# A change to a kernel

A Trainium2 kernel in Tile. Each change is traced through the code before it is run; then its result is given, and at the end why.

## The inputs

From the reference program:

~~~python
D_MODEL = 1024
BATCH = 1
SEQ = 256
DEPTH = 2
MEM_LEN = 256
LRU_WIDTH = D_MODEL // 2
LRU_BLOCKS = 8
LRU_BLOCK_DIM = LRU_WIDTH // LRU_BLOCKS
LRU_CONV = 4
LRU_C = 8.0
NSA_HEADS = 8
NSA_KV_HEADS = 2
HEAD_DIM = 64
CMP_LEN = 32
CMP_STRIDE = 16
CMP_HIDDEN = 128
SEL_BLOCK = 64
SEL_TOP = 16
WINDOW = 512
NSA_QBLOCK = 64
ROPE_THETA = 500000.0
ROT_DIM = HEAD_DIM // 4
SC_WIDTH = D_MODEL
SC_CONV = 3
XA_HEADS = 4
XA_HEAD_DIM = D_MODEL // XA_HEADS
N_GROUPS = 4
EXPERTS_PER_GROUP = 4
N_EXPERTS = N_GROUPS * EXPERTS_PER_GROUP
TOP_K = 2
D_EXPERT = D_MODEL // 2
EPS = 1e-6
NEG = -1e30
FORCE = 1e9
N_EVEN = (DEPTH + 1) // 2
N_ODD = DEPTH // 2
MIX_WIDTH = LRU_WIDTH + NSA_HEADS * HEAD_DIM
EVEN_SPLITS = (LRU_WIDTH, LRU_WIDTH, NSA_HEADS * HEAD_DIM) + (NSA_KV_HEADS * HEAD_DIM,) * 6 + (NSA_HEADS * 3,)
EVEN_PROJ = int(sum(EVEN_SPLITS))
EVEN_OFFSETS = tuple(int(o) for o in np.cumsum(EVEN_SPLITS)[:-1])
kernel_name = 'hybrid_rglru_nsa_shortconv_hmoe'
~~~

The reference program's inputs, by name, type and shape:

~~~text
x: float32 [1, 256, 1024]
mem: float32 [1, 256, 1024]
positions: int32 [1, 256]
norm_mix: float32 [2, 1024]
norm_xattn: float32 [2, 1024]
norm_mem: float32 [2, 1024]
norm_ffn: float32 [2, 1024]
norm_final: float32 [1024]
even_w_in: float32 [1, 1024, 2328]
even_w_out: float32 [1, 1024, 1024]
lru_conv_w: float32 [1, 4, 512]
lru_conv_b: float32 [1, 512]
lru_w_r: float32 [1, 8, 64, 64]
lru_b_r: float32 [1, 512]
lru_w_i: float32 [1, 8, 64, 64]
lru_b_i: float32 [1, 512]
lru_lambda: float32 [1, 512]
nsa_cmp_pos_k: float32 [1, 32, 64]
nsa_cmp_w1_k: float32 [1, 2048, 128]
nsa_cmp_w2_k: float32 [1, 128, 64]
nsa_cmp_pos_v: float32 [1, 32, 64]
nsa_cmp_w1_v: float32 [1, 2048, 128]
nsa_cmp_w2_v: float32 [1, 128, 64]
odd_w_in: float32 [1, 1024, 3072]
odd_conv_w: float32 [1, 3, 1024]
odd_w_out: float32 [1, 1024, 1024]
xa_wq: float32 [2, 1024, 1024]
xa_wk: float32 [2, 1024, 1024]
xa_wv: float32 [2, 1024, 1024]
xa_wo: float32 [2, 1024, 1024]
moe_w_group: float32 [2, 1024, 4]
moe_b_group: float32 [2, 4]
moe_w_expert: float32 [2, 1024, 16]
moe_b_expert: float32 [2, 16]
moe_w_gate: float32 [2, 16, 1024, 512]
moe_w_up: float32 [2, 16, 1024, 512]
moe_w_down: float32 [2, 16, 512, 1024]
~~~

## The kernel

This version passes the check below. Parts that the changes do not touch are left out, as marked.

~~~python
from contextlib import ExitStack, nullcontext
import numpy as np
import concourse.bass as bass
import concourse.tile as tile
from concourse import mybir
from concourse._compat import with_exitstack
F32 = mybir.dt.float32
F32R = mybir.dt.float32r
BF16 = mybir.dt.bfloat16
F16 = mybir.dt.float16
I32 = mybir.dt.int32
AF = mybir.ActivationFunctionType
ALU = mybir.AluOpType
AX = mybir.AxisListType
PSUM = bass.MemoryType.PSUM
D = 1024
T = 256
TT = 2
J = 8
NEG = -1e30
EPS = 1e-6
NE = 16
DE = 512
CAP = 64
NX = 7
SCALE = 1024.0
BREAK = 4
ROWS_PAIRS = 6
C_GELU = 0.7978845608028654
A_GELU = 0.044715
def bits(v, n):
    m, e = np.frexp(v)
    return float(np.ldexp(np.floor(np.ldexp(m, n)), int(e) - n))
def pieces(v, n, count):
    out = []
    for _ in range(count - 1):
        p = bits(v, n)
        out.append(p)
        v -= p
    out.append(float(np.float32(v)))
    return out
TWO_PI = pieces(6.283185307179586476925286766559, 10, 5)
INV_FREQ = [float(v) for v in (500000.0 ** (-np.arange(8) / 8.0)).astype(np.float32)]
@with_exitstack
def hybrid_trunk_kernel(ctx: ExitStack, tc: tile.TileContext, x, mem, positions, norm_mix, norm_xattn,
# ... lines 46 to 51 left out
    V, S, P, G = nc.vector, nc.scalar, nc.tensor, nc.gpsimd
    const = ctx.enter_context(tc.tile_pool(name="const", bufs=1))
    act8 = ctx.enter_context(tc.tile_pool(name="act8", bufs=4))
    kvp = ctx.enter_context(tc.tile_pool(name="kvp", bufs=1))
    spl = ctx.enter_context(tc.tile_pool(name="spl", bufs=3))
    sm = ctx.enter_context(tc.tile_pool(name="sm", bufs=2))
    wpool = ctx.enter_context(tc.tile_pool(name="wpool", bufs=6))
    psum = {t: ctx.enter_context(tc.tile_pool(name="ps" + t, bufs=n, space=PSUM))
            for t, n in (("A", 3), ("B", 2), ("C", 2), ("O", 1))}
    mctx = ExitStack()
    mix = mctx.enter_context(tc.tile_pool(name="mix", bufs=1))
    def bank(tag, name="ps"):
        return psum[tag].tile([128, 512], F32, tag=tag, name=name + tag)
    def busy(w, src, n, pinned=False):
        ps = bank("O", "busy")
        for _ in range(n):
            (mm if pinned else P.matmul)(ps[:, 0:src.free_size()], w, src, start=True, stop=True)
    def b8(name, dt=F32):
        return act8.tile([128, 2048], dt, tag="b8", name=name)
    def x8(shape, name, dt=F32):
        return extra.tile(shape, dt, tag="x", name=name)
    def first(n=4000):
        return tc.high_priority(offset=n)
    def mm(out, w, src, **how):
        tc.keep_in_program_order(P.matmul(out, w, src, **how))
    def behind(ins, other):
        tc.add_manual_dep(ins.ins, other.ins.name,
                          mybir.DependencyInfo(mybir.DependencyClass.NoSync, mybir.DependencyReason.DATA))
    def turn(out, src):
        tc.keep_in_program_order(P.transpose(out, src, ident))
    ones_b = const.tile([128, 128], BF16, name="ones_b")
    V.memset(ones_b, 1.0)
    busy(ones_b, ones_b[:, None, :].to_broadcast([128, 4, 128]), 16)
    h = const.tile([128, TT, D], F32, name="h")
    for tt in range(TT):
        nc.sync.dma_start(h[:, tt, :], x[0, tt * 128:(tt + 1) * 128, :])
    jp = mix.tile([128, 128], I32, name="jp")
    G.iota(jp, pattern=[[1, 128]], base=0, channel_multiplier=-1)
    ident = const.tile([128, 128], F32, name="ident")
    V.tensor_scalar(ident, jp, 0.0, None, op0=ALU.is_equal)
    ident_b = const.tile([128, 128], BF16, name="ident_b")
    V.tensor_copy(ident_b, ident)
    caus_b = mix.tile([128, 128], BF16, name="caus_b")
    V.tensor_scalar(caus_b, jp, 0.0, NEG, op0=ALU.is_gt, op1=ALU.mult)
    upper_b = const.tile([128, 128], BF16, name="upper_b")
    V.tensor_scalar(upper_b, jp, 0.0, None, op0=ALU.is_gt)
    iota64 = const.tile([128, CAP], F32, name="iota64")
    G.iota(iota64, pattern=[[1, CAP]], base=1, channel_multiplier=0, allow_small_or_imprecise_dtypes=True)
    earlier = const.tile([128, 4, 4], F32, name="earlier")
    G.iota(earlier, pattern=[[1, 4], [-1, 4]], base=0, channel_multiplier=0, allow_small_or_imprecise_dtypes=True)
    V.tensor_scalar(earlier, earlier, 0.0, None, op0=ALU.is_gt)
    cm_i = mix.tile([128, TT, 15], F32, name="cm_i")
    G.iota(cm_i, pattern=[[128, TT], [-16, 15]], base=-31, channel_multiplier=1,
           allow_small_or_imprecise_dtypes=True)
    cm01 = mix.tile([128, TT, 15], F32, name="cm01")
    V.tensor_scalar(cm01, cm_i, 0.0, None, op0=ALU.is_ge)
    cmneg = mix.tile([128, TT, 15], F32, name="cmneg")
    V.tensor_scalar(cmneg, cm_i, 0.0, NEG, op0=ALU.is_lt, op1=ALU.mult)
    four_id = const.tile([128, 32], F32, name="four_id")
# ... lines 111 to 113 left out
    mhalf = const.tile([128, 2], F32, name="mhalf")
    V.memset(mhalf, -0.5)
    side = const.tile([128, 2], F32, name="side")
    G.iota(side, pattern=[[127, 2]], base=-63, channel_multiplier=1, allow_small_or_imprecise_dtypes=True)
    V.tensor_scalar(side[:, 0:1], side[:, 0:1], 0.0, None, op0=ALU.is_le)
    V.tensor_scalar(side[:, 1:2], side[:, 1:2], 127.0, None, op0=ALU.is_gt)
    pnum = const.tile([128, 1], F32, name="pnum")
    G.iota(pnum, pattern=[[0, 1]], base=0, channel_multiplier=1, allow_small_or_imprecise_dtypes=True)
    dram = ctx.enter_context(tc.tile_pool(name="rows_of", bufs=1, space=bass.MemoryType.DRAM))
    Yd = [dram.tile([2 * T, D], F32, name=f"yd{l}") for l in range(2)]
    def clear_rows():
        z = mix.tile([128, D], F32, name="zero", tag="Pu", bufs=2)
        G.memset(z, 0.0)
        for l in range(2):
            for c in range(4):
                nc.gpsimd.dma_start(Yd[l][c * 128:(c + 1) * 128, :], z)
    gains = {}
    def load_gain(nm, src, l):
        t = const.tile([128, J], F32, name=f"{nm}{l}")
        nc.sync.dma_start(t, src[l].rearrange("(p j) -> p j", j=J))
        gains[nm, l] = t
    rows = mix.tile([104, 128], F32, name="rows")
# ... lines 136 to 150 left out
    def load_router(l, mp):
        t = mp.tile([128, J, 32], F32, name=f"wr{l}", tag="s2", bufs=3)
# ... lines 153 to 156 left out
        b = const.tile([128, 20], F32, name=f"rb{l}")
# ... lines 158 to 163 left out
    def square_sum(src, acc, eng, junk=None):
        if junk is None:
            junk = spl.tile([128, 512], BF16, name="junk" + eng, tag="hi" if eng == "S" else "lo")
        if eng == "S":
            S.activation(junk, src, AF.Square, accum_out=acc)
        else:
            V.scalar_tensor_tensor(junk, src, 1.0, src, op0=ALU.mult, op1=ALU.mult, accum_out=acc)
    def sumsq(src, engs="SV"):
        ss = sm.tile([128, 2, TT], F32, name="ss")
        for tt in range(TT):
            for half in range(2):
                square_sum(src[:, tt, half * 512:(half + 1) * 512], ss[:, half, tt:tt + 1], engs[half])
        return ss
    ss_of_h = []
    def h_add(tt, half, ps, ss=None):
        hs = h[:, tt, half * 512:(half + 1) * 512]
        V.tensor_add(hs, hs, ps)
        if ss is not None:
            square_sum(hs, ss[:, half, tt:tt + 1], "S", ps)
    def new_ss():
        ss = sm.tile([128, 2, TT], F32, name="ss2")
        ss_of_h.append(ss)
        return ss
    def rstd_of(ss, tt=None, rs=None, after=None):
        ms = sm.tile([128, TT], F32, name="ms")
        if rs is None:
            rs = sm.tile([128, TT], F32, name="rs")
        c = slice(0, TT) if tt is None else slice(tt, tt + 1)
        total = V.tensor_add(ms[:, c], ss[:, 0, c], ss[:, 1, c])
        if after is not None:
            behind(total, after)
        V.tensor_scalar(ms[:, c], ms[:, c], 1.0 / D, EPS, op0=ALU.mult, op1=ALU.add)
        G.tensor_tensor(rs[:, c], ms[:, c], mhalf[:, c], op=ALU.pow)
        return rs
    def halves(t):
        return [t[:, tt, :] for tt in range(TT)]
# ... lines 200 to 204 left out
        hi = b8(name + "h", F32R).rearrange("p (j t) -> p j t", j=J)
        lo = b8(name + "l", F32R).rearrange("p (j t) -> p j t", j=J)
# ... lines 207 to 218 left out
    def wtile(shape, name="w"):
        return wpool.tile(shape, F32, tag="w", name=name)
    def load_cols(w2d, c0, n, jlo, jn):
        t = wtile([128, jn, n])
        nc.sync.dma_start(t, w2d.rearrange("(p j) n -> p j n", j=J)[:, jlo:jlo + jn, c0:c0 + n])
        return t
    def load_blk(w2d, c0, n, klo, kn):
        t = wtile([128, kn, n])
        nc.sync.dma_start(t, w2d.rearrange("(k p) n -> p k n", p=128)[:, klo:klo + kn, c0:c0 + n])
        return t
    def split(t):
        a, n = t.shape[1], t.shape[2]
        hi = spl.tile([128, a, n], F32R, tag="hi", name="hi")
        lo = spl.tile([128, a, n], F32R, tag="lo", name="lo")
        S.copy(hi, t)
        V.tensor_sub(lo, t, hi.bitcast(F32))
        return hi, lo
    def unit_splits(t):
        if isinstance(t, list):
            return t
        n = t.shape[2]
        per = 1024 // n
        out = []
        for s0 in range(0, t.shape[1], per):
            hi, lo = split(t[:, s0:s0 + per, :])
            out += [(hi[:, jj], lo[:, jj]) for jj in range(per)]
        return out
    def proj_T(loads, xh, xl, ps):
        for load, k0 in loads:
            parts = unit_splits(load())
            for tt in range(TT):
                sl = slice(tt * 128, (tt + 1) * 128)
                for jj, (hi, lo) in enumerate(parts):
                    k = k0 + jj
                    P.matmul(ps[tt], xh[:, k, sl], hi, start=(k == 0), stop=False)
                    P.matmul(ps[tt], xh[:, k, sl], lo, start=False, stop=False)
                    P.matmul(ps[tt], xl[:, k, sl], hi, start=False, stop=(k == J - 1))
            yield
    def proj_F(loads, xh, xl, ps):
        for load, k0 in loads:
# ... lines 259 to 262 left out
            for js in groups:
                for b in range(nf // 2):
                    for low in range(2):
                        for f in (2 * b, 2 * b + 1):
                            o, fs = ps[b][:, f % 2, :], slice(f * 128, (f + 1) * 128)
                            for jj in js:
                                (hi, lo), k = parts[jj], k0 + jj
                                if low:
                                    P.matmul(o, lo[:, fs], xh[:, k, :], start=False, stop=(k == J - 1),
                                             skip_group_check=True)
                                else:
                                    P.matmul(o, hi[:, fs], xh[:, k, :], start=(k == 0 and f % 2 == 0), stop=False,
                                             skip_group_check=True)
                                    P.matmul(o, hi[:, fs], xl[:, k, :], start=False, stop=False,
                                             skip_group_check=True)
            yield
    def col_loads(w2d, c0, n=512):
        if n == 256:
            return [(lambda: load_cols(w2d, c0, n, 0, 8), 0)]
        return [(lambda j0=j0: load_cols(w2d, c0, n, j0, 4), j0) for j0 in (0, 4)]
    def blk_loads(w2d, c0):
        return [(lambda k0=k0: load_blk(w2d, c0, 512, k0, 4), k0) for k0 in (0, 4)]
    def gen_F(w2d, c0, n, xh, xl, use, loads=None):
        ps = [bank("A", "F").rearrange("p (f t) -> p f t", f=2) for _ in range(n // 256)]
        for last, _ in enumerate(proj_F(loads or col_loads(w2d, c0, n), xh, xl, ps)):
            if last == (0 if n == 256 else 1):
                for i, b in enumerate(ps):
                    use(i, b)
            yield
    def gen_T(loads, xh, xl, use):
        ps = [bank("A", "T") for _ in range(TT)]
        for last, _ in enumerate(proj_T(loads, xh, xl, ps)):
            if last == 1:
                for tt in range(TT):
                    use(tt, ps[tt])
            yield
    def run(gen, n=10 ** 6):
        for _ in range(n):
            if next(gen, 0) == 0:
                return
    kv_tiles = {}
    rs_mem = const.tile([128, TT], F32, name="rs_mem")
    def gen_kv(l):
        m = kvp.tile([128, 2048], F32, tag="VM", name=f"mem{l}").rearrange("p (t d) -> p t d", t=TT)
# ... lines 307 to 312 left out
        KT = kvp.tile([128, J, T], F32, tag="KT", name="KT")
        for half in range(2):
            def use(i, b):
                S.copy(KT[:, half * 4 + 2 * i:half * 4 + 2 * i + 2, :], b)
            yield from gen_F(xa_wk[l], half * 512, 512, mh, ml, use)
        VM = kvp.tile([128, TT, D], F32, tag="VM", name="VM")
        kv_tiles[l] = KT, VM
        for half in range(2):
            def use(tt, b):
                S.copy(VM[:, tt, half * 512:(half + 1) * 512], b)
            yield from gen_T(col_loads(xa_wv[l], half * 512), mh, ml, use)
    def out_proj(loads_of, xh, xl, first_half_done=None):
        ss = new_ss()
        for half in range(2):
            def use(tt, b):
                if half and tt and first_half_done:
                    first_half_done()
                h_add(tt, half, b, ss)
            run(gen_T(loads_of(half), xh, xl, use))
    def cross_attn(l, kv, n_before, n_mid, first_half_done):
# ... lines 333 to 337 left out
            def use(i, b):
                S.copy(qT[:, half * 4 + 2 * i:half * 4 + 2 * i + 2, :], b)
            run(gen_F(xa_wq[l], half * 512, 512, xh, xl, use))
        run(kv, n_mid)
        KT, VM = kv_tiles[l]
        Pt = x8([128, TT, 4, T], "Pt")
        PT = x8([128, 2, 4, T], "PT")
        scale = 1.0 / 16.0
        units = [(tt, hp) for tt in range(TT) for hp in range(2)]
        sco = {}
        def score(u):
            tt, hp = units[u]
            s = sco[u] = bank("B", "s").rearrange("p (h m) -> p h m", h=2)
            for hh in range(2):
                hd = 2 * hp + hh
                for k in range(2):
                    P.matmul(s[:, hh, :], qT[:, 2 * hd + k, tt * 128:(tt + 1) * 128], KT[:, 2 * hd + k, :],
                             start=(k == 0), stop=(k == 1))
        with first():
            score(0)
            score(1)
            for u, (tt, hp) in enumerate(units):
                s = sco.pop(u)
                mx = sm.tile([128, 2], F32, name="xmx")
                V.tensor_reduce(mx, s, axis=AX.X, op=ALU.max)
                nm = sm.tile([128, 2], F32, name="xnm")
                V.tensor_scalar(nm, mx, -scale, None, op0=ALU.mult)
                su = sm.tile([128, 2], F32, name="xsu")
                for hh in range(2):
                    S.activation(Pt[:, tt, 2 * hp + hh, :], s[:, hh, :], AF.Exp, bias=nm[:, hh:hh + 1],
                                 scale=scale, accum_out=su[:, hh:hh + 1])
                rc = sm.tile([128, 2], F32, name="xrc")
                V.reciprocal(rc, su)
                for hh in range(2):
                    pv = Pt[:, tt, 2 * hp + hh, :]
                    V.tensor_scalar(pv, pv, rc[:, hh:hh + 1], None, op0=ALU.mult)
                if u + 2 < len(units):
                    score(u + 2)
                pt = bank("C", "t").rearrange("p (m h t) -> p m h t", m=2, h=2)
                for hh in range(2):
                    for m in range(2):
                        P.transpose(pt[:, m, hh, :], Pt[:, tt, 2 * hp + hh, m * 128:(m + 1) * 128], ident)
                S.copy(PT[:, :, 2 * hp:2 * hp + 2, tt * 128:(tt + 1) * 128], pt)
        oh = b8("oh", F32R).rearrange("p (f t) -> p f t", f=J)
        ol = b8("ol", F32R).rearrange("p (f t) -> p f t", f=J)
# ... lines 383 to 392 left out
    def route(mp, l, lp, rs, meanwhile):
        def small(name, *shape):
            return sm.tile([128] + list(shape), F32, name=name, bufs=1)
        NG = 5 * TT
        lo = small("lo", NG, 4)
# ... lines 398 to 401 left out
        scratch = mp.tile([128, 512], F32, name="scratch", tag="s2", bufs=3)
        above, ties = (scratch[:, i * 160:(i + 1) * 160].rearrange("p (g e f) -> p g e f", e=4, f=4) for i in (0, 1))
        V.tensor_tensor(ties, a, b, op=ALU.is_equal)
        V.tensor_mul(ties, ties, earlier[:, None, :, :].to_broadcast([128, NG, 4, 4]))
        V.tensor_tensor(above, a, b, op=ALU.is_gt)
        V.tensor_add(above, above, ties)
        rank = small("rank", NG, 4)
        V.tensor_reduce(rank, above, axis=AX.X, op=ALU.add)
# ... lines 410 to 412 left out
        def experts(x):
            return x.rearrange("p (t g) e -> p t g e", t=TT)[:, :, 1:5, :]
        def group_of(x):
            return x.rearrange("p (t g) e -> p t g e", t=TT)[:, :, 0, :]
        shape = [128, TT, 4, 4]
        gsel = group_of(one)[:, :, :, None].to_broadcast(shape)
        selb = sm.tile([128, TT, NE], BF16, name="selb", bufs=1)
        V.tensor_tensor(selb.rearrange("p t (g e) -> p t g e", g=4), experts(s12), gsel, op=ALU.mult)
        cps = bank("C", "cnt")[:, 0:48].rearrange("p (a e) -> p a e", a=3)
        P.matmul(cps[:, 0, :], upper_b, selb[:, 0, :], start=True, stop=True)
        P.matmul(cps[:, 1, :], ones_b, selb[:, 0, :], start=True, stop=False)
        P.matmul(cps[:, 1, :], upper_b, selb[:, 1, :], start=False, stop=True)
        P.matmul(cps[:, 2, :], ones_b, selb[:, 0, :], start=True, stop=False)
        P.matmul(cps[:, 2, :], ones_b, selb[:, 1, :], start=False, stop=True)
        meanwhile()
        posm = small("posm", TT, NE)
        V.scalar_tensor_tensor(posm, cps[:, 0:2, :], 1.0, selb, op0=ALU.add, op1=ALU.mult)
        over = sm.tile([128, 1], I32, name="over", bufs=1)
        vals = sm.tile([128, TT, NE, 5], BF16, name="vals", bufs=1)
        posm2 = sm.tile([128, TT, NE], F32, name="posm2", bufs=1)
        def rest(after):
            m1, m2 = small("m1", NG), small("m2", NG)
            behind(V.tensor_reduce(m1, lo, axis=AX.X, op=ALU.max), after)
            two, gx = small("two", NG, 4), small("gx", TT, 4)
            G.tensor_sub(two, s12, one)
            t5 = m1.rearrange("p (t g) -> p t g", t=TT)
            G.tensor_sub(gx, group_of(lo), t5[:, :, 0:1].to_broadcast([128, TT, 4]))
            S.activation(gx, gx, AF.Exp)
            second = small("second", NG, 4)
            G.tensor_mul(second, two, lo)
            behind(V.tensor_reduce(m2, second, axis=AX.X, op=ALU.add), after)
            gs = small("gs", TT)
            V.tensor_reduce(gs, gx, axis=AX.X, op=ALU.add)
            V.reciprocal(gs, gs)
            G.tensor_sub(m2, m2, m1)
            S.activation(m2, m2, AF.Exp)
            wa, wb = small("wa", NG), small("wb", NG)
            V.tensor_scalar(wa, m2, 1.0, None, op0=ALU.add)
            V.reciprocal(wa, wa)
            w5 = wa.rearrange("p (t g) -> p t g", t=TT)
            G.tensor_mul(w5, w5, gs[:, :, None].to_broadcast([128, TT, 5]))
            G.tensor_mul(wb, wa, m2)
            first_w = small("second", NG, 4)
            G.tensor_mul(first_w, one, wa[:, :, None].to_broadcast([128, NG, 4]))
            G.tensor_mul(two, two, wb[:, :, None].to_broadcast([128, NG, 4]))
            G.tensor_add(two, two, first_w)
            gate = small("gate", TT, NE)
            G.tensor_tensor(gate.rearrange("p t (g e) -> p t g e", g=4), experts(two), gsel, op=ALU.mult)
            left = small("left", TT, NE)
            G.tensor_copy(vals[:, :, :, 0], gate)
            G.tensor_sub(left, gate, vals[:, :, :, 0])
            G.tensor_copy(vals[:, :, :, 1], left)
            G.tensor_sub(vals[:, :, :, 2], left, vals[:, :, :, 1])
            G.tensor_copy(vals[:, :, :, 3], pnum[:, :, None].to_broadcast([128, TT, NE]))
            for tt in range(TT):
                G.tensor_scalar(vals[:, tt, :, 4].rearrange("p (g e) -> p g e", g=4), rank[:, tt * 5 + 1:tt * 5 + 5, :],
                                2.0, float(tt - 8), op0=ALU.mult, op1=ALU.add)
            G.tensor_copy(posm2, posm)
            cmax = small("cmax", 1)
            behind(V.tensor_reduce(cmax, cps[:, 2, :], axis=AX.X, op=ALU.max), after)
            V.tensor_scalar(over, cmax, float(-CAP), None, op0=ALU.add)
        return vals, posm, posm2, over, rest
    def dispatch(mp, l, xs, vals, posm, e0, n, by_rows, x_tag="XgT", late=None):
        Pm = mp.tile([128, TT, n, CAP], F16, name="Pm", tag="s2", bufs=3)
# ... lines 477 to 479 left out
        N = n * CAP
        Xg = [mp.tile([128, J, 128], F32, name="XgT", tag=x_tag) for _ in range(n // 2)]
        per = 512 // N
        def gather(lo, hi):
# ... lines 484 to 489 left out
            for j0, parts in steps:
                for jj in range(per):
                    for tt, part in parts:
                        mm(banks[j0][:, jj, :], xs[part][:, tt, :, j0 + jj], Pm[:, tt].rearrange("p e s -> p (e s)"),
                           start=(jj == 0 and (tt, part) == order[0]), stop=((tt, part) == order[-1]),
                           skip_group_check=True)
            for pi in range(n // 2):
                for j in range(lo, hi):
# ... lines 498 to 504 left out
        pairs = [[X] for X in Xg]
        def rest():
            for pi in range(n // 2):
                ps = bank("C", "pt")
                vp = ps[:, 0:10]
                hot = [Pm[:, tt, 2 * pi:2 * pi + 2, :].rearrange("p e s -> p (e s)") for tt in range(TT)]
                for tt in range(TT):
                    mm(vp, hot[tt], vals[:, tt, e0 + 2 * pi:e0 + 2 * pi + 2, :].rearrange("p e c -> p (e c)"),
                       start=(tt == 0), stop=(tt == TT - 1))
                v2 = sm.tile([128, 2, 5], F32, name="v2")
                V.tensor_tensor(v2, vp.rearrange("p (e c) -> p e c", e=2),
                                side[:, :, None].to_broadcast([128, 2, 5]), op=ALU.mult)
                V.tensor_add(v2[:, 0, :], v2[:, 0, :], v2[:, 1, :])
                gsl = sm.tile([128, 1], F32, name="gslr", tag="gsl" + x_tag, bufs=3 if x_tag == "XgT" else 1)
                V.tensor_reduce(gsl, v2[:, 0, 0:3], axis=AX.X, op=ALU.add)
                if by_rows:
                    row = sm.tile([128, 2], I32, name="row", tag="row" + x_tag, bufs=3 if x_tag == "XgT" else 1)
                    V.scalar_tensor_tensor(v2[:, 1, 0:1], v2[:, 0, 4:5], 128.0, v2[:, 0, 3:4], op0=ALU.mult, op1=ALU.add)
                    if x_tag == "XgT":
                        V.tensor_scalar(row[:, 0:1], v2[:, 1, 0:1], 1024.0, None, op0=ALU.add)
                    else:
                        for nh in range(2):
                            V.tensor_scalar(row[:, nh:nh + 1], v2[:, 1, 0:1], 2.0, 2048.0 + nh, op0=ALU.mult, op1=ALU.add)
                    pairs[pi] += [row, gsl]
                    continue
                for tt in range(TT):
                    mm(ps[:, 256 + tt * 128:256 + (tt + 1) * 128], hot[tt], ident_b, start=True, stop=True)
                PT = mp.tile([128, T], F32R, name="PT", tag="XgO")
                V.tensor_copy(PT, ps[:, 256:512])
                pairs[pi] += [PT, gsl]
        gather(0, J)
        return pairs, rest
    DOWN = [(0, D, j, 1) for j in range(4)]
    DOWN_EACH = [(0, D, j, 2) for j in (0, 2)]
    DOWN_LAST = [(c0, 512, j, 2) for c0 in (0, 512) for j in (0, 2)]
    DOWN_ROWS = [(c0, 512, j, 1) for c0 in (0, 512) for j in range(4)]
    def way_of(n):
        return (2, DOWN) if n == 0 else (2, DOWN_LAST) if n == NE // 2 - 1 else (4, DOWN_EACH)
    def pair_chunks(l, e0, step, down):
        parts = []
        for w3 in (moe_w_gate[l], moe_w_up[l]):
            parts.append([((step, DE, False), w3[e0:e0 + 2].rearrange("e (p j) f -> p e j f", j=J)[:, :, j0:j0 + step, :])
                          for j0 in range(0, J, step)])
        w3 = moe_w_down[l][e0:e0 + 2].rearrange("e (p j) n -> p e j n", j=4)
        parts.append([((jn, cn, cn < D), w3[:, :, j0:j0 + jn, c0:c0 + cn]) for c0, cn, j0, jn in down])
        return parts
    def chunks_in_turn(l):
        for e in range(0, NE, 2):
            yield from sum(pair_chunks(l, e, 1, DOWN_ROWS), [])
    def chunks_ahead(l):
        down = []
        for n in range(NE // 2):
            gate, up, next_down = pair_chunks(l, 2 * n, *way_of(n))
            yield from down + gate + up if n == BREAK else gate + down + up
            down = next_down
        yield from down
    class Stream:
        def __init__(self, chunks, ring, held=2):
            self.chunks, self.ring, self.n, self.free, self.ready, self.sizes = list(chunks), ring, 0, len(ring), [], []
            self.place, self.end = 0, len(self.chunks) - held
            self.fill()
        def release(self):
            self.end = len(self.chunks)
            self.fill()
        def load(self):
            self.free += self.sizes.pop(0)
            self.fill()
        def fill(self):
            while self.n < self.end:
                (rows_, cols, half_rows), src = self.chunks[self.n]
                size = 2 if rows_ * cols == 2048 else 1
                if size > self.free:
                    return
                self.n += 1
                self.free -= size
                self.sizes.append(size)
                self.ready.append(self.each(rows_, cols, src) if size == 2 else self.both(rows_, cols, src, half_rows))
        def slot(self):
            self.place += 1
            return self.ring[(self.place - 1) % len(self.ring)]
        def each(self, rows_, cols, src):
            out = []
            for i in range(2):
                slot = self.slot()
                n = rows_ // len(slot)
                tiles = []
                for part, (pool, tag) in enumerate(slot):
                    t = pool.tile([128, n, cols], F32, tag=tag, name="we")
                    nc.sync.dma_start(t, src[:, i, part * n:(part + 1) * n, :])
                    tiles.append(t)
                out.append((n, tiles))
            return lambda i, jj: out[i][1][jj // out[i][0]][:, jj % out[i][0]]
        def both(self, rows_, cols, src, half_rows):
            slot = self.slot()
            if len(slot) == 1:
                (pool, tag), = slot
                t = pool.tile([128, 2, rows_, cols], F32, tag=tag, name="we")
# ... lines 602 to 608 left out
            for i, (pool, tag) in enumerate(slot):
                t = pool.tile([128, rows_, cols], F32, tag=tag, name="we")
# ... lines 611 to 613 left out
        def take(self):
            return self.ready.pop(0)
    class Direct:
        def __init__(self, chunks, pool):
            self.chunks, self.pool = chunks, pool
        def take(self):
            _, src = next(self.chunks)
            out = []
            for i in range(2):
                t = self.pool.tile([128, 1, 512], F32, tag="s2", name="wov", bufs=3)
                G.dma_start(t, src[:, i])
                out.append(t)
            return lambda i, jj: out[i][:, jj]
        def load(self):
            pass
    def expert_pair(mp, l, stream, pair, step, cuts, by_rows, ss=None, rest=None, start=False, hold=False):
        XgT = pair[0]
        acc = {}
        for nm in "gu":
            acc[nm] = bank("A", "e" + nm)
            for j0 in range(0, J, step):
                with first() if rest and start else nullcontext():
                    ws = stream.take()
                    for jj in range(step):
                        j = j0 + jj
                        for i in range(2):
                            mm(acc[nm][i * 64:(i + 1) * 64, :], XgT[:, j, i * 64:(i + 1) * 64], ws(i, jj),
                               start=(j == 0), stop=(j == J - 1))
                    stream.load()
                    if rest and nm == ("u" if start else "g") and j0 + step == J // 2:
                        rest()
                        rest = None
                if j0 + step in ((J // 2, J) if nm == "g" else (J // 2, J - step) if ss is not None else ()):
                    yield
        PT, gsl = pair[1:]
        hs = mp.tile([128, DE], F32, name="hs", tag="s2", bufs=3)
        S.activation(hs, acc["g"], AF.Tanh, scale=0.5)
        V.scalar_tensor_tensor(hs, hs, 1.0, acc["g"], op0=ALU.add, op1=ALU.mult)
        V.scalar_tensor_tensor(hs, hs, 0.5, acc["u"], op0=ALU.mult, op1=ALU.mult)
        yield
        hp = bank("C", "h").rearrange("p (j s) -> p j s", j=4)
        h4 = hs.rearrange("p (f j) -> p f j", j=4)
        for j in range(4):
            turn(hp[:, j, :], h4[:, :, j])
        hT = mp.tile([128, 4, 128], F32, name="hT", tag="s2", bufs=3)
        S.copy(hT, hp)
        yield
        py = [bank("B", "ey") for _ in range(2)] if cuts is DOWN_ROWS else [bank("A", "ey"), bank("O", "ey")]
        def down(nh, j, i, w):
            mm(py[nh][i * 64:(i + 1) * 64, :], hT[:, j, i * 64:(i + 1) * 64], w, start=(j == 0), stop=(j == 3))
        def back_by_rows(nh):
            if cuts is DOWN_ROWS:
                y = mp.tile([128, 512], F32, name="yo", tag="s2", bufs=3)
                S.activation(y, py[nh], AF.Copy, scale=gsl)
                G.indirect_dma_start(out=Yd[l].rearrange("r (h n) -> (r h) n", h=2),
                                     out_offset=bass.IndirectOffsetOnAxis(ap=PT[:, nh:nh + 1], axis=0), in_=y,
                                     in_offset=None, bounds_check=4 * T - 1, oob_is_err=False)
                return
            if nh == 0:
                rows_.append(mp.tile([128, D], F32, name="y", bufs=1))
                S.activation(rows_[0][:, 0:512], py[nh], AF.Copy, scale=gsl)
                return
            V.tensor_scalar(rows_[0][:, 512:D], py[nh], gsl, None, op0=ALU.mult)
            G.indirect_dma_start(out=Yd[l], out_offset=bass.IndirectOffsetOnAxis(ap=PT[:, 0:1], axis=0), in_=rows_[0],
                                 in_offset=None, bounds_check=2 * T - 1, oob_is_err=False)
        rows_ = []
        def out_of_psum(nh):
            if by_rows:
                return back_by_rows(nh)
            if nh == 0:
                rows_.append(mp.tile([128, D], F32R, name="yh", tag="y", bufs=1))
            yh = rows_[0][:, nh * 512:(nh + 1) * 512]
            yl = mp.tile([128, 512], F32R, name="yl", tag="s2", bufs=3)
            S.activation(yh, py[nh], AF.Copy, scale=gsl)
            low = V.scalar_tensor_tensor(yl, py[nh], gsl, yh.bitcast(F32), op0=ALU.mult, op1=ALU.subtract)
            if ss is not None:
                tc.keep_in_program_order(low)
            back.append((nh, yh, yl))
        def to_tokens():
            nh, yh, yl = back.pop(0)
            for tt in range(TT):
                po = bank("B" if ss is None or nh == 0 else "A", "po")
                ts_ = slice(tt * 128, (tt + 1) * 128)
                mm(po, PT[:, ts_], yh, start=True, stop=False)
                mm(po, PT[:, ts_], yl, start=False, stop=True)
                if ss is None:
                    h_add(tt, nh, po)
                else:
                    sums.append((tt, nh, po))
        def last_sums():
            for tt, nh, po in sums:
                h_add(tt, nh, po, ss)
        back, sums = [], []
        for c0, cn, j0, jn in cuts:
# ... lines 708 to 712 left out
                        down(nh, j0 + jj, i, ws(i, jj)[:, nh * 512 - c0:nh * 512 - c0 + 512])
            stream.load()
            if hold and j0 == 0:
                yield
            if j0 + jn == 4:
                if back:
                    to_tokens()
# ... lines 720 to 724 left out
            if back:
                yield
        last_sums()
    scaled = []
    def scale_half(s, tt, after=None):
        with first():
            if tt == 0:
                s[:] = [sm.tile([128, TT], F32, name=nm) for nm in ("rs", "rsx")]
                s.append(act8.tile([128, 2, TT, D], F16, tag="b8", name="xs"))
            rs, rsx, xsb = s[:3]
            rstd_of(ss_of_h[-1], tt, rs, after)
            V.tensor_scalar(rsx[:, tt:tt + 1], rs[:, tt:tt + 1], SCALE, None, op0=ALU.mult)
            s.append(S.activation(xsb[:, 0, tt, :], h[:, tt, :], AF.Copy, scale=rsx[:, tt:tt + 1]))
    def moe(l, ring, fill=None, n_fill=0):
        with ExitStack() as mctx:
            mp = mctx.enter_context(tc.tile_pool(name=f"moe{l}", bufs=1, reuse_waits="tile"))
            with first():
                load_router(l, mp)
            if fill is not None:
                run(fill, n_fill)
            stream = Stream(chunks_ahead(l), ring)
            with first():
                rs, rsx, xsb, high0 = scaled[:4]
                xsh, xsl = xsb[:, 0], xsb[:, 1]
                low = V.scalar_tensor_tensor(xsl[:, 0, :], h[:, 0, :], rsx[:, 0:1], xsh[:, 0, :],
                                             op0=ALU.mult, op1=ALU.subtract)
                tc.keep_in_program_order(low)
                scale_half(scaled, 1, low)
                hT = [mp.tile([128, TT, 4, 128], F32, name="hTr", tag=t) for t in ("XgT", "XgO")]
                lg = bank("C", "lg")[:, 0:T].rearrange("p (t n) -> p t n", t=TT)
                lp = bank("C", "lp")[:, 0:2 * 32].rearrange("p (t e) -> p t e", t=TT)
                lgT = mp.tile([128, TT, 128], F32, name="lgT", tag="s2", bufs=3)
                def transposed(tt, half):
                    ps = bank("B", "n")
                    for k in range(4):
                        P.transpose(ps[:, k * 128:(k + 1) * 128],
                                    h[:, tt, (4 * half + k) * 128:(4 * half + k + 1) * 128], ident)
                    copied = (S.copy if half else V.tensor_copy)(hT[half][:, tt].rearrange("p k t -> p (k t)"), ps)
                    if half and tt:
                        behind(copied, high0)
                    for k in range(4):
                        mm(lg[k * 32:(k + 1) * 32, tt, :], wr[l][:, 4 * half + k, :], hT[half][:, tt, k, :],
                           start=(half == 0 and tt == 0), stop=(half == 1), skip_group_check=True)
                def by_token(tt):
                    copied = V.tensor_copy(lgT[:, tt, :], lg[:, tt, :])
                    if tt:
                        behind(copied, low)
                    mm(lp[:, tt, :], lgT[:, tt, :], four_id, start=True, stop=True)
                for half in range(2):
                    for tt in range(TT):
                        if half and tt:
                            busy(ident, h[:, 0, 0:256], 2, True)
                        transposed(tt, half)
# ... lines 778 to 781 left out
                def low_part(half):
                    c = slice(half * 512, (half + 1) * 512)
                    tc.keep_in_program_order(
                        V.scalar_tensor_tensor(xsl[:, 1, c], h[:, 1, c], rsx[:, 1:2], xsh[:, 1, c],
                                               op0=ALU.mult, op1=ALU.subtract))
                xs = [xsb[:, i].rearrange("p t (a j) -> p t a j", j=J) for i in range(2)]
                vals, posm, posm2, over, gates = route(mp, l, lp, rs, lambda: low_part(0))
            def overflow():
                n_over = nc.values_load(over[0:1, 0:1])
                with tc.If(n_over > 0):
                    with tc.For_i(0, 3, 1):
                        V.tensor_scalar(posm2, posm2, float(-CAP), None, op0=ALU.add)
                        rest = Direct(chunks_in_turn(l), mp)
                        for e in range(0, NE, 2):
                            pairs, last_part = dispatch(mp, l, xs, vals, posm2, e, 2, True, "XgO")
                            last_part()
                            run(expert_pair(mp, l, rest, pairs[0], 1, DOWN_ROWS, True))
            def get_rows():
                yrs = [wtile([128, TT, D], "yr") for _ in range(2)]
                for r, yr in enumerate(yrs):
                    for tt in range(TT):
                        nc.sync.dma_start(yr[:, tt, :], Yd[l][r * T + tt * 128:r * T + (tt + 1) * 128, :])
                return yrs
            def experts():
                for n in range(NE // 2):
                    with first() if n == 0 else nullcontext():
                        (pair,), last_part = dispatch(mp, l, xs, vals, posm, 2 * n, 2, n < ROWS_PAIRS,
                                                      late=None if n else (lambda: low_part(1), gates))
                    if n == BREAK:
                        last_part()
                    last = n == NE // 2 - 1
                    yield expert_pair(mp, l, stream, pair, *way_of(n), n < ROWS_PAIRS,
                                      new_ss() if last else None, None if n == BREAK else last_part, n == 0, n == BREAK - 1)
            pairs = experts()
# ... lines 816 to 849 left out
    def even_mixer(kv_fill):
        w = even_w_in[0]
        load_gain("mix", norm_mix, 0)
        xh, xl = norm_T(h, rstd_of(sumsq(h)), gains["mix", 0], "x",
                        halves(kvp.tile([128, TT, D], F32, tag="KT", name="xs")))
        Xp = mix.tile([128, 2, 2, 128], F32, name="Xp")
        def use_kc(i, ps):
            for kv in range(2):
                for g in range(2):
                    for par in range(2):
                        (V.tensor_copy if par else S.copy)(Xp[par * 64:(par + 1) * 64, kv, g, :],
                                                           ps[g * 64:(g + 1) * 64, kv, par::2])
        run(gen_F(w, 1536, 256, xh, xl, use_kc))
        wgl = mix.tile([128, J, 24], F32, name="wgl")
        nc.sync.dma_start(wgl, w.rearrange("(p j) n -> p j n", j=J)[:, :, 2304:2328])
        load_rows()
        pos_i = mix.tile([128, TT], I32, name="pos_i")
        nc.sync.dma_start(pos_i, positions[0].rearrange("(t p) -> p t", p=128))
        w2 = {}
        for nm, src in (("k", nsa_cmp_w2_k), ("v", nsa_cmp_w2_v)):
            t = mix.tile([128, 64], F32, name=f"w2{nm}")
            nc.sync.dma_start(t, src[0])
            w2[nm] = t
        kv_tm = mix.tile([128, TT, 512], F32, name="kv_tm")
        run(gen_T(col_loads(w, 1792), xh, xl, lambda tt, b: S.copy(kv_tm[:, tt, :], b)))
        glh = mix.tile([128, J, 24], F32R, name="glh")
        gll = mix.tile([128, J, 24], F32R, name="gll")
# ... lines 877 to 879 left out
        for k in range(J):
            P.matmul(glp, glh[:, k, :], xh[:, k, :], start=(k == 0), stop=False)
            P.matmul(glp, glh[:, k, :], xl[:, k, :], start=False, stop=False)
            P.matmul(glp, gll[:, k, :], xh[:, k, :], start=False, stop=(k == J - 1))
        glT = mix.tile([24, T], F32, name="glT")
        V.tensor_copy(glT, glp)
# ... lines 886 to 895 left out
        pf = mix.tile([128, TT], F32, name="pf", bufs=1)
        V.tensor_copy(pf, pos_i)
        def t16(name):
            return mix.tile([128, TT, 8], F32, name=name, bufs=1)
# ... lines 900 to 904 left out
        def rint(o, i, sc):
            V.tensor_scalar(o, i, sc, magic, op0=ALU.mult, op1=ALU.add)
            V.tensor_scalar(o, o, -magic, None, op0=ALU.add)
# ... lines 908 to 910 left out
        def red(kk, f):
            V.scalar_tensor_tensor(r, kk, -f, r, op0=ALU.mult, op1=ALU.add)
# ... lines 913 to 930 left out
        q_tm = mix.tile([128, TT, 512], F32, name="q_tm", tag="qtm")
        def use_q(tt, b):
            S.copy(q_tm[:, tt, :].rearrange("p (hh g d) -> p g hh d", g=2, hh=4),
                   b.rearrange("p (g hh d) -> p g hh d", g=2, hh=4))
        run(gen_T(col_loads(w, 1024), xh, xl, use_q))
        kcT = mix.tile([128, 2, 15], F32, name="kcT")
        vc = mix.tile([64, 2, 64], F32, name="vc")
        G.memset(kcT, 0.0)
        G.memset(vc, 0.0)
        for kv in range(2):
            Xq = mix.tile([128, 16, 2, 16], F32, name="Xq", tag="Pu", bufs=2)
# ... lines 942 to 954 left out
            four = mix.tile([128, 128], F32, name="four")
            V.tensor_copy(four, parts)
            hp = bank("B", "cp")[:, 0:32]
            P.matmul(hp, four, four_id, start=True, stop=True)
            hp = hp.rearrange("p (g n) -> p g n", g=2)[:, :, 0:15]
            hcT = mix.tile([128, 2, 15], F32, name="hcT")
            t1 = mix.tile([128, 2, 15], F32, name="ht1")
            S.activation(t1, hp, AF.Square)
            V.tensor_scalar(t1, t1, A_GELU, 1.0, op0=ALU.mult, op1=ALU.add)
            V.tensor_mul(t1, t1, hp)
            S.activation(t1, t1, AF.Tanh, scale=C_GELU)
            V.tensor_scalar(t1, t1, 0.5, 0.5, op0=ALU.mult, op1=ALU.add)
            V.tensor_mul(hcT, t1, hp)
            o2 = bank("B", "cp")
            for g in range(2):
# ... lines 970 to 975 left out
        qr = mix.tile([128, TT, 512], F32, name="qr", tag="qr")
        G.tensor_copy(qr.rearrange("p t (h d) -> p (t h) d", d=64)[:, :, 16:],
                      q_tm.rearrange("p t (h d) -> p (t h) d", d=64)[:, :, 16:])
        rt = [mix.tile([128, 8, 8], F32, name=f"rt{i}", bufs=1) for i in range(4)]
        def rope(srcs, dsts, tt, n):
            a, b = srcs
            shp = [128, n, 8]
            c_b = cs[:, tt, None, :].to_broadcast(shp)
            s_b = sn[:, tt, None, :].to_broadcast(shp)
            tl = [t[:, 0:n, :] for t in rt]
            V.tensor_mul(tl[0], a, c_b)
            V.tensor_mul(tl[1], b, s_b)
            V.tensor_mul(tl[2], b, c_b)
            V.tensor_mul(tl[3], a, s_b)
            V.tensor_sub(dsts[0], tl[0], tl[1])
            V.tensor_add(dsts[1], tl[2], tl[3])
        qnT = mix.tile([128, 4, T], F32, name="qnT")
        qrT = mix.tile([128, 4, T], F32, name="qrT")
        kT = mix.tile([128, 2, T], F32, name="kT")
# ... lines 995 to 1011 left out
        gates = mix.tile([128, TT, 8, 3], F32, name="gates")
# ... lines 1013 to 1018 left out
        xlr = mix.tile([128, 4, T + 3], F32, name="xlr", tag="xlr")
# ... lines 1020 to 1022 left out
        on = mix.tile([128, 4, T], F32, name="on")
        Pc = mix.tile([128, 4, 2, 32], F32, name="Pc")
        G.memset(Pc, 0.0)
        for tt in range(TT):
# ... lines 1027 to 1033 left out
            mx = mix.tile([128, 4, 2], F32, name="cmx", bufs=2)
# ... lines 1035 to 1037 left out
            su = mix.tile([128, 4, 2], F32, name="csu", bufs=2)
# ... lines 1039 to 1042 left out
            V.tensor_mul(Pc4, Pc4, cm01[:, tt, None, None, :].to_broadcast([128, 4, 2, 15]))
            pt = bank("C", "pt")[:64, :].rearrange("p (h t) -> p h t", h=4)
            for hh in range(4):
                P.transpose(pt[:, hh, :], Pc[:, hh].rearrange("p g n -> p (g n)"), ident)
            PcT = mix.tile([64, 4, 128], F32, name="PcT", tag="PTu", bufs=2)
# ... lines 1048 to 1050 left out
            N = 128 * (tt + 1)
            units = [(br, h0) for br in range(2) for h0 in range(0, 4, nh)]
            for ui, (br, h0) in enumerate(units):
                Pu = mix.tile([128, 2, nh, N], F32, name="Pu", tag="Pu", bufs=2)
# ... lines 1055 to 1063 left out
                mx = mix.tile([128, 2, nh], F32, name="smx", tag="smx", bufs=2)
                for g in range(2):
                    V.tensor_reduce(mx[:, g, :], ss[g], axis=AX.X, op=ALU.max)
                nm = mix.tile([128, 2, nh], F32, name="snm", tag="snm", bufs=2)
                V.tensor_scalar(nm, mx, -sc, None, op0=ALU.mult)
                su = mix.tile([128, 2, nh], F32, name="ssu", tag="ssu", bufs=2)
# ... lines 1070 to 1076 left out
                for g in range(2):
# ... lines 1078 to 1082 left out
                    PT = mix.tile([128, tt + 1, nh, 128], F32, name="PTu", tag="PTu", bufs=2)
# ... lines 1084 to 1090 left out
        def t4(name):
            return mix.tile([128, 4], F32, name=name, bufs=1)
# ... lines 1093 to 1097 left out
        G.tensor_tensor(y, ee, y, op=ALU.pow)
# ... lines 1099 to 1112 left out
        hb = mix.tile([128, 8], F32, name="hb", bufs=1)
        V.tensor_scalar(hb, RT[:, 20:28], 0.5, None, op0=ALU.mult)
        bd = {}
        for nm, src in (("r", lru_w_r), ("i", lru_w_i)):
            t = mix.tile([128, 4, 128], F32, name=f"bd{nm}")
# ... lines 1118 to 1123 left out
        gel = mix.tile([128, 4, T], F32, name="gel")
        run(gen_F(w, 512, 512, xh, xl, lambda i, b: S.copy(gel[:, 2 * i:2 * i + 2, :], b)))
        xc = mix.tile([128, 4, T], F32, name="xc", tag="qr")
        tr = mix.tile([128, 4, T], F32, name="tr")
        ti = mix.tile([128, 4, T], F32, name="ti")
        rc = mix.tile([128, 4, T], F32, name="rc", tag="qtm")
        tg = mix.tile([128, 4, T], F32, name="tg", tag="xlr")
# ... lines 1131 to 1147 left out
        G.tensor_scalar(tg, tg, A_GELU, 1.0, op0=ALU.mult, op1=ALU.add)
        G.tensor_mul(tg, tg, gel)
        S.activation(tg, tg, AF.Tanh, scale=C_GELU)
        G.tensor_scalar(tg, tg, 1.0, None, op0=ALU.add)
# ... lines 1152 to 1165 left out
        def loads(half):
            c0 = half * 512
            def attn_rows():
                b = wtile([128, 4, 512])
                for g in range(2):
                    nc.sync.dma_start(b[g * 64:(g + 1) * 64], even_w_out[0, 512 + g * 256:768 + g * 256, c0:c0 + 512]
                                      .rearrange("(k d) n -> d k n", d=64))
                return b
            return [(lambda: load_blk(even_w_out[0], c0, 512, 0, 4), 0), (attn_rows, 4)]
        out_proj(loads, yh, yl)
    def odd_mixer(kv, n_before):
# ... lines 1177 to 1180 left out
        def cut_first():
            t = early[0][0]()
            hi, lo = (spl.tile([128, 2, 512], F32R, tag=nm, name=nm) for nm in ("hi", "lo"))
            tc.keep_in_program_order(S.copy(hi, t[:, 0:2]))
            tc.keep_in_program_order(V.tensor_sub(lo, t[:, 0:2], hi.bitcast(F32)))
            cut.extend((hi[:, jj], lo[:, jj]) for jj in range(2))
            hi, lo = split(t[:, 2:4])
            cut.extend((hi[:, jj], lo[:, jj]) for jj in range(2))
            early[0] = (lambda: cut, 0)
        with first():
            xh, xl = norm_T(h, rstd_of(ss_of_h[-1]), gains["mix", 1], "x",
                            [spl.tile([128, D], F32, name="xs", tag=t) for t in ("hi", "lo")], meanwhile=cut_first)
# ... lines 1193 to 1211 left out
            def use_b(i, ps):
                y2 = yc[:, 2 * i:2 * i + 2, :]
                fs = slice(4 * half + 2 * i, 4 * half + 2 * i + 2)
                V.tensor_mul(y2, y2, ps)
                S.copy(yh[:, fs, :], y2)
                V.tensor_sub(yl[:, fs, :], y2, yh[:, fs, :].bitcast(F32))
            run(gen_F(w, c0, 512, xh, xl, use_b))
        out_proj(lambda half: blk_loads(odd_w_out[0], half * 512), yh, yl)
    RT = const.tile([128, 104], F32, name="RT")
# ... lines 1221 to 1223 left out
    extra = ctx.enter_context(tc.tile_pool(name="extra", bufs=NX, reuse_waits="tile"))
# ... lines 1225 to 1239 left out
    gf = extra.tile([128, D], F32, name="gf", tag="x")
# ... lines 1241 to 1252 left out
_INS = ['x', 'mem', 'positions', 'norm_mix', 'norm_xattn', 'norm_mem', 'norm_ffn', 'norm_final', 'even_w_in',
# ... lines 1254 to 1257 left out
_OUTS = [((1, 256, 1024), 'float32')]
def kernel(**inputs):
# ... lines 1260 to 1263 left out
    for name in _INS:
        a = np.ascontiguousarray(inputs[name])
        arrays[f"in_{name}_dram"] = a
        args.append(nc.dram_tensor(f"in_{name}_dram", a.shape, mybir.dt.from_np(a.dtype), kind="ExternalInput").ap())
    for i, (shape, dtype) in enumerate(_OUTS):
        dt = mybir.dt.from_np(np.dtype(dtype))
        args.append(nc.dram_tensor(f"out_{i}_dram", shape, dt, kind="ExternalOutput").ap())
# ... lines 1271 to 1275 left out
~~~

## The check

Each version is built for the chip and then run in the instruction-level simulator with its race detector on. The run must end, and the outputs must be finite and agree with the reference within bounds. A version can fail by a data race, a semaphore race, a deadlock, NaN or inf, wrong values, a read of memory that it has not written, or a refusal by the build. The simulator fills memory that was never written with NaN and refuses most reads of bytes that still belong to an earlier tile. Tile gives a tile its slot at its first write; tiles of one tag take their slots in the order in which the code first writes them, while other ready work may be reordered; a deadlock over slots is found when the kernel is built. The race detector takes semaphore waits and drains, with what follows from them, as order. Queue order serves between TensorE's matmuls and transposes, except in the row-tile case below; on another engine it does not order a compute instruction's write after an earlier compute instruction's read, whatever the distance. It also counts as data races, when nothing orders them, two engines on one PSUM bank and 32-partition quadrant, reads included; two matmuls from different row tiles of one tiling mode into one bank and quadrant; and two Pool instructions in which different Q7 cores both read or both write the same 16 partitions, the cores being counted from each operand's start partition. A wait on an engine's compute instruction covers its earlier compute instructions. Most reads of SBUF or PSUM bytes last written under another tensor's name are refused, padding included.

## Change 1, to the kernel above

~~~diff
--- before.py
+++ after.py
@@ -505,7 +505,7 @@
         pairs = [[X] for X in Xg]
         def rest():
             for pi in range(n // 2):
-                ps = bank("C", "pt")
+                ps = bank("C" if x_tag == "XgT" else "B", "pt")
                 vp = ps[:, 0:10]
                 hot = [Pm[:, tt, 2 * pi:2 * pi + 2, :].rearrange("p e s -> p (e s)") for tt in range(TT)]
                 for tt in range(TT):
@@ -630,7 +630,7 @@
         XgT = pair[0]
         acc = {}
         for nm in "gu":
-            acc[nm] = bank("A", "e" + nm)
+            acc[nm] = bank("C" if cuts is DOWN_ROWS else "A", "e" + nm)
             for j0 in range(0, J, step):
                 with first() if rest and start else nullcontext():
                     ws = stream.take()
@@ -651,11 +651,12 @@
         V.scalar_tensor_tensor(hs, hs, 1.0, acc["g"], op0=ALU.add, op1=ALU.mult)
         V.scalar_tensor_tensor(hs, hs, 0.5, acc["u"], op0=ALU.mult, op1=ALU.mult)
         yield
-        hp = bank("C", "h").rearrange("p (j s) -> p j s", j=4)
+        hp = bank("B" if cuts is DOWN_ROWS else "C", "h").rearrange("p (j s) -> p j s", j=4)
         h4 = hs.rearrange("p (f j) -> p f j", j=4)
         for j in range(4):
             turn(hp[:, j, :], h4[:, :, j])
-        hT = mp.tile([128, 4, 128], F32, name="hT", tag="s2", bufs=3)
+        hT = (mp.tile([128, D], F32, name="hT", tag="y", bufs=1)[:, 0:512].rearrange("p (j s) -> p j s", j=4) if hold
+              else mp.tile([128, 4, 128], F32, name="hT", tag="s2", bufs=3))
         S.copy(hT, hp)
         yield
         py = [bank("B", "ey") for _ in range(2)] if cuts is DOWN_ROWS else [bank("A", "ey"), bank("O", "ey")]
@@ -713,6 +714,7 @@
                         down(nh, j0 + jj, i, ws(i, jj)[:, nh * 512 - c0:nh * 512 - c0 + 512])
             stream.load()
             if hold and j0 == 0:
+                branch[:] = [py[0]]
                 yield
             if j0 + jn == 4:
                 if back:
@@ -725,7 +727,9 @@
             if back:
                 yield
         last_sums()
-    scaled = []
+    scaled, branch = [], []
+    nought = const.tile([128, 32], BF16, name="nought")
+    G.memset(nought, 0.0)
     def scale_half(s, tt, after=None):
         with first():
             if tt == 0:
@@ -789,6 +793,8 @@
             def overflow():
                 n_over = nc.values_load(over[0:1, 0:1])
                 with tc.If(n_over > 0):
+                    P.matmul(branch[0][0:32, 0:32], nought, ident_b[:, 0:32], start=False, stop=False,
+                             skip_group_check=True)
                     with tc.For_i(0, 3, 1):
                         V.tensor_scalar(posm2, posm2, float(-CAP), None, op0=ALU.add)
                         rest = Direct(chunks_in_turn(l), mp)
~~~

### Trace

1. The diff, hunk by hunk.
 - `dispatch.rest`: `pt` takes a "B" bank when `x_tag` is "XgO" (the branch), otherwise "C" as before.
 - `expert_pair`: `eg`/`eu` take "C" banks when `cuts is DOWN_ROWS`, otherwise "A".
 - `hp` takes "B" under DOWN_ROWS, otherwise "C". With `hold`, `hT` is the first 512 columns of a [128, 1024] F32 tile of tag "y" (bufs=1), otherwise tag "s2".
 - At the held yield, `branch[:] = [py[0]]`.
 - New list `branch`; new const tile `nought` [128, 32] BF16, zeroed on Pool.
 - `overflow`: inside the `If`, before the loop, a matmul of `nought` by `ident_b[:, 0:32]` into `branch[0][0:32, 0:32]`, with `start=False`.

2. Which pair is held? `hold` receives `n == BREAK - 1`, so n = 3. `way_of(3)` is `(4, DOWN_EACH)`, that is, cuts `(0, D, 0, 2)` and `(0, D, 2, 2)`. After the first cut j = 0 and 1 have been multiplied for both column halves. `py` there is `[bank("A"), bank("O")]`, so `branch[0]` is an "A" bank holding a partial sum. The branch's own calls leave `hold` False and never overwrite the list. The call of `overflow()` lies in left-out lines 816 to 849; the printed lines show only that the held yield exists and that the list is filled before it.

3. Does the added matmul change the partial sum? `down` at j = 0 writes `py[0][0:64]` and `py[0][64:128]` with `start=True`. Per the Trainium skill's PSUM page, such a start clears bits only in the bank and the quadrants written, and the write sets the bits. So i = 0 sets quadrants 0 and 1, and i = 1 sets 2 and 3 without touching the first two. The added matmul has no start, M = 32 and N = 32, and meets set bits in quadrant 0: it adds. Each addend is a sum of 0 times an identity entry, so the values stay. The later j = 2, 3 add on. Values close.

4. Are the operands legal and written? `nought` [128, 32] is the stationary operand, `ident_b[:, 0:32]` the moving one, both BF16 in SBUF on 128 partitions; the output is fp32 in PSUM, 32 columns, inside one bank. `G.memset(nought, 0.0)` fills all of it when the kernel is set up, and `V.tensor_copy(ident_b, ident)` all of the other; both are in the bufs=1 const pool, never recycled. No Pool operand is in PSUM.

5. Could it race with its neighbours? The neighbours on that bank are `down` matmuls, also contracting over 128 partitions, hence no different row tiles. Queue order serves between TensorE instructions there. No other engine touches `py[0]` until `back_by_rows(0)`, whose activation depends on the last matmul. When the `If` is not taken, the accumulation is as before.

6. The tag "y" slot: can `hT` of pair 3 wait on itself? The earlier holder is pair 2's `y`, written in `back_by_rows` and released by its indirect DMA. `chunks_ahead` yields gate 3, down 2, up 3, so pair 2's downs come before up 3, while pair 3's `hT` follows its `eu`. The earlier holder therefore precedes it. The next holder is pair 3's own `y`, first written from `py[0]`. That needs the `hT` readers done: the j = 2, 3 matmuls for both halves.

7. Is `y` asked for before the nh = 1 matmuls have been written? The `down` line sits in the cut's inner loops, and `stream.load()` follows them at the cut's level; the test `if j0 + jn == 4` comes after that, and left-out lines 720 to 724 come later still. So all the readers of `hT` precede. They need `ws` and the banks, not "y". Pair 4's `y` follows pair 3's. No cycle.

8. Does the branch ask for tag "y"? With `by_rows` True and DOWN_ROWS, `back_by_rows` returns early with `yo` in "s2". It never takes "y", so the held `hT` is harmless across the branch. In "s2" the branch uses `Pm`, two `wov` per take, `hs`, `hT` and `yo` over three slots. Moving the held `hT` out leaves one more slot than before.

9. PSUM counts in the branch, one trip: `pt` takes one "B" bank, which `v2`'s multiply releases. `eg` and `eu` take both "C" banks, released by the `hs` operations. `hp` takes one "B", released by `S.copy(hT, hp)`. Then `py` takes two "B": the second takes `hp`'s bank once the copy is done, and that copy reads only what the transposes wrote. The next e takes `pt` in "B" after an activation has read `py`. The middle trip e = 6 and the last e = 14 repeat this. The bank of `gather` is in left-out lines; its banks are filled and copied before `eg` is needed.

10. Does anything outside hold "C" or "B" across the `If`? `cnt` is last read by `cmax`, which makes `over`, read by `values_load` before the `If`. Pair 3's `hp` is read before its first down. Pair 4's `pt` is consumed by its `last_part()`, which waits on nothing after the branch. `po` banks exist only for pairs 6 and 7. "A" now holds only `py[0]` of pair 3 across the branch, and the branch's `expert_pair` asks for no "A". No slot cycle appears.

11. Does the pinned position contradict other order? Pair 3's j = 0, 1 matmuls come first, then the branch by write order on `py[0]`, then j = 2, 3. The `mm` calls are kept in program order, which is the same sequence as the generator's yield implies. The branch reads `posm2`, `vals`, `xs` and `over`, all written earlier by `gates` at n = 0.

12. Data in the moved tiles: `hT` is sliced to 512 columns, rearranged to [128, 4, 128], written in full by `S.copy` and read only there. `y` then writes both halves before its DMA. `eg` and `eu` start at j = 0 in both 64-partition halves. Space: `nought` adds 64 bytes per partition before padding; the total cannot be formed from the printed lines.

13. Weighing. The riskiest new access is the zero matmul into the open accumulation; it is closed by `start=True` at j == 0 in `down`, which leaves the bits set. The second risk, the single "y" slot, is closed by the chunk order of `chunks_ahead`. What remains open is the unseen call site of `overflow()` and the unseen space total. The forecast is a pass.

Verdict before the run: it passes the check (chance of passing: 75 in 100).

### Result

The version passed the check.

## Why change 1 passed

A near version deadlocked:

~~~text
DeadlockException: Deadlock detected!
Tile vals_7956 (needed by I-8038, InstTensorCopy from kernel.py::466) is waiting for a slot of tag 'vals' (without tag= or offset=, a tile's tag is its name) of pool 'sm' (bufs=1); all of that tag's slots are held by vals_2708.
Tile Pm_3425 (needed by I-3411, BassTileConditionalBlock from kernel.py::796) is waiting for a slot of tag 's2' of pool 'moe0' (bufs=3); only 1 of that tag's slots is held (by hT_3388), but this control-flow block can't start until as many are free as its body uses.
[cut]
~~~

From that version to this one (the hunks that bear on the fault; 3 others are left out):

~~~diff
--- before.py
+++ after.py
@@ -652,17 +652,14 @@
         V.scalar_tensor_tensor(hs, hs, 0.5, acc["u"], op0=ALU.mult, op1=ALU.mult)
         yield
-        hp = bank("C", "h").rearrange("p (j s) -> p j s", j=4)
+        hp = bank("B" if cuts is DOWN_ROWS else "C", "h").rearrange("p (j s) -> p j s", j=4)
         h4 = hs.rearrange("p (f j) -> p f j", j=4)
         for j in range(4):
             turn(hp[:, j, :], h4[:, :, j])
-        hT = mp.tile([128, 4, 128], F32, name="hT", tag="s2", bufs=3)
+        hT = (mp.tile([128, D], F32, name="hT", tag="y", bufs=1)[:, 0:512].rearrange("p (j s) -> p j s", j=4) if hold
+              else mp.tile([128, 4, 128], F32, name="hT", tag="s2", bufs=3))
         S.copy(hT, hp)
         yield
         py = [bank("B", "ey") for _ in range(2)] if cuts is DOWN_ROWS else [bank("A", "ey"), bank("O", "ey")]
         def down(nh, j, i, w):
-            if branch and j:
-                behind(P.matmul(py[nh][i * 64:(i + 1) * 64, :], hT[:, j, i * 64:(i + 1) * 64], w, start=False,
-                                stop=(j == 3)), branch.pop())
-                return
             mm(py[nh][i * 64:(i + 1) * 64, :], hT[:, j, i * 64:(i + 1) * 64], w, start=(j == 0), stop=(j == 3))
         def back_by_rows(nh):
@@ -718,4 +715,5 @@
             stream.load()
             if hold and j0 == 0:
+                branch[:] = [py[0]]
                 yield
             if j0 + jn == 4:
@@ -791,8 +791,9 @@
                 xs = [xsb[:, i].rearrange("p t (a j) -> p t a j", j=J) for i in range(2)]
                 vals, posm, posm2, over, gates = route(mp, l, lp, rs, lambda: low_part(0))
-            marks = []
             def overflow():
                 n_over = nc.values_load(over[0:1, 0:1])
                 with tc.If(n_over > 0):
+                    P.matmul(branch[0][0:32, 0:32], nought, ident_b[:, 0:32], start=False, stop=False,
+                             skip_group_check=True)
                     with tc.For_i(0, 3, 1):
                         V.tensor_scalar(posm2, posm2, float(-CAP), None, op0=ALU.add)
@@ -802,6 +803,4 @@
                             last_part()
                             run(expert_pair(mp, l, rest, pairs[0], 1, DOWN_ROWS, True))
-                            marks[:] = [P.matmul(bank("C", "mark")[:, 0:128], ident_b, ident_b, start=True, stop=True)]
-                branch[:] = marks
             def get_rows():
                 yrs = [wtile([128, TT, D], "yr") for _ in range(2)]
~~~

The held pair is the risk: pair 3 stops after j = 0, 1 and its j = 2, 3 matmuls come after the overflow branch, so its `hT` stays live across it. The branch's body uses tag "s2" (three slots).

The rule comes from the message: a "control-flow block can't start until as many are free as its body uses". In the near version `hT_3388`, likely the held pair's, occupied one "s2" slot. Its release needed j = 2, 3, and `behind(..., branch.pop())` put the first of those behind a mark matmul inside the branch. Block and tile therefore waited on each other; layer 1's `vals` waiting on `vals_2708` is likely the consequence, since the branch still reads it.

Here `hT = (mp.tile([128, D], F32, name="hT", tag="y", bufs=1)... if hold` takes the held tile out of "s2", and the branch never asks for "y": under `DOWN_ROWS` it writes `yo` and returns. Order now comes from the zero matmul into `branch[0]`, which is `py[0]`: it writes the bytes that j = 0, 1 wrote and j = 2, 3 write again. With `start=False` it adds 0 to set bits, so the partial sum stays.

On a chip. No chip run of this version is shown, and a pass in the simulator leaves that open.

The trace in hindsight. Step 8 decided it: the branch takes no "y", and the held `hT` leaves "s2". It did not state that the block needs its "s2" slots free all at once; the message supplies that.

Step 11 is false: "`posm2`, `vals`, `xs` and `over`, all written earlier by `gates`". `xs` is a view of `xsb`, written by `scale_half`, the first `low` operation and `low_part`; `gates` fills only the other three.

Step 10's "A" occupancy, step 9's `gather` bank and step 2's call site rest on left-out lines. The pass settles, for the simulator, the call site and the space total left open in step 13.

When a tile stays live across a conditional block and its last readers are ordered behind that block, check that the tile's tag leaves as many slots free as the block's body takes for tiles that it first writes, since the build wants them before the block starts.
